# A change to a kernel

A Trainium2 kernel in raw Bass. Each change is traced through the code before it is run; then its result is given, and at the end why.

## The inputs

From the reference program:

~~~python
D_MODEL = 1024
BATCH = 1
SEQ = 512
DEPTH = 1
HEAD_DIM = 64
H_NSA = 4
H_DIL = 6
H_SB = 6
DIL_PAIRS = ((128, 1), (512, 4), (2048, 16))
N_DIL_GROUPS = len(DIL_PAIRS)
H_PER_DIL = H_DIL // N_DIL_GROUPS
CMP_LEN = 32
CMP_STRIDE = 16
CMP_HIDDEN = 128
SEL_BLOCK = 64
SEL_TOPK = 16
WIN_NSA = 512
Q_BLOCK = 128
D_FF = 4 * D_MODEL
N_SOFTMAX_HEADS = H_NSA + H_DIL
RMS_EPS = 1e-6
NEG_INF = -1e30
FORCE_BONUS = 1e4
NSA_Q_W = H_NSA * HEAD_DIM
NSA_KV_W = 6 * HEAD_DIM
NSA_GATE_W = 3 * H_NSA
DIL_W = 3 * H_DIL * HEAD_DIM
SB_W = 3 * H_SB * HEAD_DIM
D_PROJ = NSA_Q_W + NSA_KV_W + NSA_GATE_W + DIL_W + SB_W
PROJ_SPLITS = (NSA_Q_W, NSA_Q_W + NSA_KV_W, NSA_Q_W + NSA_KV_W + NSA_GATE_W,
               NSA_Q_W + NSA_KV_W + NSA_GATE_W + DIL_W)
D_CAT = (H_NSA + H_PER_DIL + H_SB) * HEAD_DIM
DEPTH_2 = 2
CHUNK = 64
N_MIXERS = 2
RWKV_HEAD = 64
RWKV_HEADS = D_MODEL // RWKV_HEAD
DECAY_LORA = 64
AAA_LORA = 64
MV_LORA = 32
GATE_LORA = 160
GN_EPS = 64e-5
CONV_WIDTH = 31
def setup_inputs(seed=0):
    out = dict(first_inputs(seed))
    for name, value in second_inputs(seed + 1).items():
        if name != "x":
            out[name + "_2"] = value
    return out
def setup_inputs(seed=0):
    import zlib
    import numpy as np
    out = dict(_drawn_inputs(seed))
    spreads = {}
    factors = {'norm_mix': 3.493,
     'qk_gain_nsa': 8.0,
     'qk_gain_dil': 8.0,
     'cmp_pe': 2.995,
     'mem_norm_g_2': 8.0,
     'norm_xattn_g_2': 8.0,
     'rwkv_w1_2': 3.434,
     'rwkv_w2_2': 3.43,
     'rwkv_ln_g_2': 3.316,
     'rwkv_ln_b_2': 8.0,
     'conv_b_in_2': 7.59,
     'conv_dw_b_2': 4.285,
     'conv_ln_g_2': 2.875,
     'conv_ln_b_2': 8.0,
     'conv_b_out_2': 5.16}
    for name, (base, spread) in spreads.items():
        noise = np.random.default_rng([zlib.crc32(name.encode()), seed]).standard_normal(out[name].shape)
        drawn = base * np.exp(spread * noise) if base else spread * noise
        out[name] = jnp.asarray(drawn.astype(out[name].dtype))
    for name, factor in factors.items():
        out[name] = (out[name] * factor).astype(out[name].dtype)
    return out
~~~

## The kernel

This version passes the check below. Parts that the changes do not touch are left out, as marked.

~~~python
from contextlib import ExitStack
import numpy as np
import concourse.bass as bass
from concourse import mybir
F32 = mybir.dt.float32
F32R = mybir.dt.float32r
ACT = mybir.ActivationFunctionType
ALU = mybir.AluOpType
AX = mybir.AxisListType
P = 128
T = 512
D = 1024
KD = D // P
# ... lines 14 to 43 left out
CONST_SIZES = [("ident", 128), ("blockones", 128), ("negtri", 128), ("m4", 512), ("cum", 129), ("own", 2 * HEAD_TILES - 2 + 64),
               ("fan_scale", 1), ("fan_bias", 1),
               ("dist", 4 * 512), ("dist_cmp", 4 * 32),
               ("fan", HEAD_TILES * P), ("pick", 4 * HEAD_TILES - 2), ("spread", HEAD_TILES * P)]
CST = {}
_at = 0
for _n, _s in CONST_SIZES:
    CST[_n] = _at
    _at += _s
N_CONST = _at
N_KEEP = CST["dist"]
class Signal:
    def __init__(self, nc, name):
        self.sem = nc.alloc_semaphore(name)
# ... lines 58 to 62 left out
        self.sem, self.base = signal.sem, signal.base
# ... lines 64 to 75 left out
class Core:
    def __init__(self, nc):
# ... lines 78 to 80 left out
        self.chunk = 0
# ... lines 82 to 107 left out
    def cst(self, name, w):
        return self.consts[:, CST[name]:CST[name] + w]
# ... lines 110 to 118 left out
class Start:
    EPS = [1e-6, 64e-6, 64e-5, 1e-5, 1.0]
    def __init__(self, k, a, hs, st):
# ... lines 122 to 124 left out
        self.vecs, self.consts, self.made = k.marks("vecs_landed", "consts_landed", "made")
# ... lines 126 to 129 left out
        self.handed = self.marks[3]
# ... lines 131 to 144 left out
    def scalar(self, act):
# ... lines 146 to 148 left out
        act.dma_start(k.consts[:, :], self.a["consts"][:, 0:N_KEEP]).then_inc(self.consts.sem, 16)
# ... lines 150 to 160 left out
        act.wait_ge(self.consts.sem, self.consts(16))
# ... lines 162 to 194 left out
def open_ring(k, arena, n_chunks):
# ... lines 196 to 199 left out
    k.first, k.limit = k.chunk, k.chunk + n_chunks
# ... lines 201 to 219 left out
class Linear:
    def __init__(self, k, m_tiles, kt, src, act=None, vector=None, pool=None, width=T, feed=None, unroll=False,
# ... lines 222 to 230 left out
        self.marks = k.marks("chunk_used", "bank_free", "weights_hi", "weights_lo", "fed")
# ... lines 232 to 235 left out
        self.chunk, self.c0 = k.chunk, k.chunk - k.first
        self.n_split = min(N, k.limit - k.chunk - AHEAD)
        self.lead = k.lead
        self.n_load = min(N, k.limit - k.chunk - self.lead)
        self.ending = self.n_split < N
        self.raw, self.w, self.slots = k.raw, k.w, k.slots()
        k.chunk += N
# ... lines 243 to 249 left out
        if feed is not None:
            k.advance(kt, "fed")
    def sync(self, sp):
        used, free, hi_r, lo_r, fed = self.marks
        lead = self.lead
        def load(i, j):
# ... lines 256 to 260 left out
            at = self.chunk + j + lead
# ... lines 262 to 270 left out
    def tensor(self, pe):
        k, src, kt, per, width = self.k, self.src, self.kt, self.per, self.width
        used, free, hi_r, lo_r, fed = self.marks
# ... lines 274 to 293 left out
        for i in range(self.n_groups) if by_tile else passes(
# ... lines 295 to 297 left out
            if first_group and self.feed is not None:
                assert per == 1
                for q in range(kt):
                    pe.wait_ge(fed.sem, fed(q + 1))
# ... lines 302 to 350 left out
    def split_hi(self, e, i, n):
        used, free, hi_r, lo_r, fed = self.marks
# ... lines 353 to 357 left out
    def split_lo(self, e, i, n):
        used, free, hi_r, lo_r, fed = self.marks
# ... lines 360 to 363 left out
        used, through = self.marks[0], (m + 1) * self.kt
# ... lines 365 to 380 left out
    def scalar(self, e):
        k, per = self.k, self.per
        used, free, hi_r, lo_r, fed = self.marks
# ... lines 384 to 391 left out
        if self.norm:
# ... lines 393 to 395 left out
            e.activation(k.root[:, :], k.ps[:, 4 - self.bank, :], ACT.Sqrt, scale=1.0 / D, bias=k.bias[1e-6]
# ... lines 397 to 403 left out
    def gpsimd(self, e):
        k, per = self.k, self.per
        used, free, hi_r, lo_r, fed = self.marks
# ... lines 407 to 466 left out
class ClosingTile:
# ... lines 468 to 495 left out
    def sums(self, pe, h):
        product, added, squared, summed, root, inverse, spread = self.closing
# ... lines 498 to 502 left out
    def spreads(self, pe, h):
        k, (product, added, squared, summed, root, inverse, spread) = self.k, self.closing
# ... lines 505 to 507 left out
        mm.then_inc(spread.sem, 1)
# ... lines 509 to 519 left out
    def squares(self, act):
        k, (product, added, squared, summed, root, inverse, spread) = self.k, self.closing
        act.wait_ge(self.last.added.sem, self.last.added(KD - 2))
        for h in range(2):
# ... lines 524 to 526 left out
            act.activation(k.root[:, 2 * h:2 * h + 2], k.ps[:, 4 + 2 * h:6 + 2 * h, 0], ACT.Sqrt, scale=1.0 / D,
# ... lines 528 to 544 left out
    def wait_spread(self, e, h):
        spread = self.closing[6]
        e.wait_ge(spread.sem, spread(h + 1))
# ... lines 548 to 550 left out
def residual(k, kt, src, tmp, per=1, bias=None, squares=True, gain=None, feed=None, early=None, bank=0, ready=None, prev=None,
# ... lines 552 to 610 left out
    stage.handed = lo_r
# ... lines 612 to 621 left out
        self.sp, self.at, self.gw, self.valid = tile("sb_sp", 2, 1280), tile("sb_at", 2, 1280), tile("gates_w", KD, 12), \
# ... lines 623 to 635 left out
        return Linear(self.k, N_PROJ, KD, hs, act=self.in_scalar, vector=self.in_vector, pool=self.in_pool,
                      fill=self.in_tensor, unroll=True, norm=True, ready=ready)
    def wait(self, e, name, n):
        e.wait_ge(self.s[name].sem, self.s[name](n))
    def done(self, ins, name, n=1):
        ins.then_inc(self.s[name].sem, n)
# ... lines 642 to 829 left out
def prepare_mixers(k, a, pr, vt, far, kc, vc):
# ... lines 831 to 833 left out
    tr, te, sq_r, ss_r, rt_r, inv_r, sp_r, nr, picked = k.sig(
        "transposed", "transposed_out", "squared", "heads_summed", "root", "inverse", "spread", "normed", "picks_loaded")
# ... lines 836 to 839 left out
    with k.tile("hn_sq", [P, 4, T], F32) as sq, k.tile("hn_rt", [P, 2, T], F32) as rt, \
# ... lines 841 to 845 left out
        def _(sp):
            c = CST["fan"]
            sp.dma_start(pos[:, :], a["cmp_pe"]).then_inc(placed.sem, 16)
            sp.dma_start(w1[:, :, :], a["cmp_w1"]).then_inc(ld.sem, 16)
            sp.dma_start(far[:, c - N_KEEP:], a["consts"][:, c:CST["pick"]]).then_inc(picked.sem, 16)
            sp.dma_start(w2[:, :], a["cmp_w2"]).then_inc(w2_ld.sem, 16)
            sp.dma_start(far[:, 0:c - N_KEEP], a["consts"][:, N_KEEP:c]).then_inc(k.sig("distances_loaded").sem, 16)
        @block.tensor
        def _(pe):
# ... lines 855 to 861 left out
            for t in range(n):
# ... lines 863 to 865 left out
                c, o = CST["own"] + 2 * HEAD_TILES - 2 - t // 2 * 2, 64 * (t % 2)
                pe.matmul(k.ps[o:o + 64, 0, :], k.consts[:, c:c + 64], sq[:, t % 4, :], start=(t < 2), stop=(t >= n - 2)
# ... lines 868 to 879 left out
            for t in range(n):
# ... lines 881 to 884 left out
                c = CST["fan"] - N_KEEP + t * P
# ... lines 886 to 1191 left out
def first_block(k, a):
    nc = k.nc
    with ExitStack() as outer:
# ... lines 1195 to 1197 left out
        with ExitStack() as mixers:
# ... lines 1199 to 1203 left out
            with ExitStack() as st:
# ... lines 1205 to 1207 left out
                run(k, start, projection.linear(hs, start.handed), projection)
                k.retire(*(f"x{m}_landed" for m in range(KD)))
            far = tile(mixers, "dist", CST["pick"] - N_KEEP)
# ... lines 1211 to 1229 left out
        up_down = mlp(k, room, hid, tmp, w_out.handed, recurrence.load)
# ... lines 1231 to 1255 left out
        stages.append(Linear(k, half, KD, k.ahead, act=act, vector=vector, norm=(n == 0), bank=4, prev=KD,
                             ready=ready if n == 0 else None))
# ... lines 1258 to 1263 left out
class Feed:
    def __init__(self, rec, i, whole, before=None):
        self.k, self.rec, self.i, self.whole, self.before = rec.k, rec, i, whole, before
        self.n = whole.shape[1]
        self.marks = rec.k.marks("mix_based", "mix_made", "fed_hi", "fed")
        self.handed = self.marks[3]
        rec.k.advance(KD, "mix_based", "mix_made", "fed_hi", "fed")
    def base(self, act, m):
        based, made, hi, fed = self.marks
        rec = self.rec
        rec.wait(act, "h_made", m + 1)
        if m >= self.n:
            act.wait_ge(fed.sem, fed(m - self.n + 1))
        act.activation(self.whole[:, m % self.n, :], rec.h[:, m, :], ACT.Copy, scale=rec.keep(self.i, m)).then_inc(based.sem, 1)
    def mix(self, v, m):
        based, made, hi, fed = self.marks
# ... lines 1280 to 1283 left out
    def rounded(self, act, m):
        based, made, hi, fed = self.marks
# ... lines 1286 to 1289 left out
    def rest(self, v, m):
        based, made, hi, fed = self.marks
        v.wait_ge(hi.sem, hi(m + 1))
        v.tensor_tensor(self.rec.xs.lo[:, m, :], self.whole[:, m % self.n, :], as_float(self.rec.xs.hi[:, m, :]), ALU.subtract
                        ).then_inc(fed.sem, 1)
# ... lines 1295 to 1373 left out
            self.feed.mix(v, m)
            if m:
                self.feed.rest(v, m - 1)
        self.feed.rest(v, KD - 1)
class Recurrence:
    C = NB
    MID = 64
    ORDER = (0, 4, 1, 5, 2, 6, 3, 7)
    SOON = 5
    def __init__(self, k, a, low):
        self.k, self.a = k, a
        at = lambda kb: Arena(k, low + 1024 * kb)
        self.xs = at(32).split("xs", KD, T)
        self.h, self.vv = at(64).tile("h", KD, T), at(64).tile("vv", KD, T)
        self.RA, self.decay = at(80).tile("RA", 2, KD, T), at(80).tile("decay", KD, NB, P)
        self.K, self.first = at(112).tile("K", KD, T), at(112).tile("xm_first", KD, T)
        self.rate, self.mixes = at(128).tile("rate", KD, T), at(128).tile("mixes", 6, T)
        s = at(144)
        self.inner_g, self.rt = s.tile("inner_g", 2, T), s.tile("kk_rt", T)
        self.sm, self.omka, self.keeps = s.tile("sm", KD, 12), s.tile("one_minus_ka", KD), s.tile("one_minus_mu", 48)
        self.picks = s.tile("picks", 4 * HEAD_TILES - 2)
        s = at(151)
        self.lora_a = at(151).tile("lora_a", KD, 288)
        self.xm, self.sq, self.wb = s.tile("xm", 4, T), s.tile("sqk", 2, T), s.tile("lora_b", 2, D)
        self.xm_last = at(151).tile("xm_last", 6, T)
        self.inner_w, self.inner_a, self.spread = s.tile("inner_w", T), s.tile("inner_a", T), s.tile("spread", D)
        assert s.at <= k.nc.sbuf_usable_end // 64 * 64
        s = at(163)
        self.E, self.Em, self.t0 = s.tile("E", 2, NB, P + 1), s.tile("Em", 2, NB, P + 1), at(172).tile("t0", T)
        s = at(151)
        self.outer, self.Ta, self.Tb = s.tile("outer", 2, 256), s.tile("Ta", 8, 64), s.tile("Tb", 8, 64)
        self.bonus = s.tile("bonus_rows", T)
        self.q0, self.q1, self.q2, self.q3 = (s.tile(n, 32, 32) for n in ("blocks0", "blocks1", "blocks2", "blocks3"))
        self.Tt = s.tile("Tt", 8, P)
        late = Arena(k, low)
        self.U, self.U64, self.X = late.tile("U", 8, P), late.tile("U64", 8, 64), late.tile("X", NB, P)
        self.M, self.MR = late.tile("M", 8, 3, P), late.tile("MR", 2, 8, P)
        self.AT, self.KT, self.VT, self.BT = late.tile("AT", NB, P), late.tile("KT", NB, P), late.tile("VT", NB, P), \
            late.tile("BT", 2, NB, P)
        self.G = late.tile("G", 2, NB, P)
        self.S, self.Ss, self.Spc, self.SA = late.tile("S", P), late.tile("Ss", 2, P), late.tile("Spc", P), \
            late.tile("SA", 2, P)
        self.wide = late.tile("spread_late", D)
        self.turned = (self.q1, self.q2), (late.tile("blocks4", 32, 32), late.tile("blocks5", 32, 32))
        assert late.at <= low + 64 * 1024
        self.m = {n: k.marks(n) for n in (
            "lora_loaded", "lora_based", "lora_mixed", "mix_used", "lora_inner", "h_made", "constant_made",
            "heads_summed", "kk_root", "kk_inverse", "rate_sums", "rates", "rate_gains",
            "decay_sums", "decays", "key_gained", "bonus_in", "bonus_sums", "bonus_kept", "spread_sums", "bonus_out",
            "cumulated", "grown", "spread", "key_normed", "vec", "small", "early_products", "gathered", "zeroed", "solve",
# ... lines 1424 to 1430 stand in the diff
    def wait(self, e, name, n):
        e.wait_ge(self.m[name].sem, self.m[name](n))
    def done(self, ins, name, n=1):
        ins.then_inc(self.m[name].sem, n)
    def half(self, hh):
        return slice(64 * hh, 64 * hh + 64)
    def chunk(self, i):
        return slice(i * P, (i + 1) * P)
    def keep(self, i, m):
        return self.keeps[:, 8 * i + m:8 * i + m + 1]
    def load(self, e):
        for dst, src in ((self.lora_a[:, :, :], self.a["lora_a"]), (self.wb[0:65, :, :], self.a["lora_b"][0:65, 0:2, :]),
                         (self.picks[:, :], self.a["consts"][:, CST["pick"]:CST["spread"]]),
                         (self.spread[0:2 * KD, :], self.a["consts"][0:2 * KD, CST["spread"]:CST["spread"] + D])):
            self.done(e.dma_start(dst, src), "lora_loaded", 16)
    def build(self, last):
        k = self.k
        used, self.free = k.marks("chunk_used", "bank_free")
        self.feed_k = Feed(self, 2, self.first)
        inputs = MixInputs(self, self.feed_k, last)
        self.k_used, self.k_free = k.marks("chunk_used", "bank_free")
        keys = Linear(k, KD, KD, self.xs, act=self.keys_scalar, vector=self.keys_vector, ready=self.feed_k.handed,
                      fill=self.keys_tensor, release=True, unroll=True)
        self.feed_r = Feed(self, 0, self.xm, keys)
        self.r_used, self.r_free = k.marks("chunk_used", "bank_free")
        queries = Linear(k, KD, KD, self.xs, act=self.queries_scalar, vector=self.queries_vector, pool=self.queries_pool,
                         ready=self.feed_r.handed, fill=self.queries_tensor, release=True, unroll=True, middle=self.queries_middle)
        self.feed_v = Feed(self, 3, self.xm_last, queries)
        self.v_used, self.v_free = k.marks("chunk_used", "bank_free")
        values = Linear(k, KD, KD, self.xs, act=self.values_scalar, vector=self.values_vector, middle=self.values_middle, ready=self.feed_v.handed,
                        fill=self.values_tensor, unroll=True)
# ... lines 1462 to 1468 stand in the diff
            feed.base(act, t - KD + 1 + feed.n)
        if t == KD - 1:
            feed.rounded(act, 0)
            for m in range(1, KD - 1):
                feed.rounded(act, m)
                if m - 1 + feed.n < KD:
                    feed.base(act, m - 1 + feed.n)
    def next_vector(self, v, feed, t):
        if 0 <= t - KD + 1 + feed.n < feed.n:
            feed.mix(v, t - KD + 1 + feed.n)
        if t == KD - 1:
            feed.rest(v, 0)
            for m in range(1, KD):
                feed.rest(v, m)
                if m - 1 + feed.n < KD:
                    feed.mix(v, m - 1 + feed.n)
    def heads_sum(self, pe, m):
        c = HEAD_TILES * 2 - 2 - 2 * m
        pe.wait_ge(self.k_free.sem, self.k_free(m + 1 + RING))
        self.done(pe.matmul(self.k.ps[0:2 * KD, 7, :], self.picks[:, c:c + 2 * KD], self.sq[:, m % 2, :], start=(m == 0),
                            stop=(m == KD - 1)), "heads_summed")
    def keys_tensor(self, pe, t):
        k, wait, done = self.k, self.wait, self.done
        if t == 0:
            wait(pe, "lora_inner", 4)
        else:
            wait(pe, "rates", t)
        done(pe.matmul(k.ps[:, 4, :], self.wb[0:64, 1, t * P:(t + 1) * P], self.inner_a[0:64, :], start=True, stop=True),
             "rate_sums")
        if t:
            wait(pe, "decays", t)
        for i in range(NB):
            mm = pe.matmul(k.ps[:, 5, self.chunk(i)], self.inner_w[0:65, self.chunk(i)], self.wb[0:65, 0, t * P:(t + 1) * P],
                           start=True, stop=True)
        done(mm, "decay_sums")
        if t:
            self.heads_sum(pe, t - 1)
    def keys_scalar(self, act, i, j):
        k, wait, done = self.k, self.wait, self.done
        t = 4 * i + j
        self.next_scalar(act, self.feed_r, t)
        act.wait_ge(self.k_used.sem, self.k_used(t + 1))
        act.activation(self.RA[:, 1, t, :], k.ps[:, j, :], ACT.Copy)
        if t >= 2:
            wait(act, "heads_summed", t - 1)
        act.activation(self.sq[:, t % 2, :], k.ps[:, j, :], ACT.Square, scale=k.vec("k_k", t)).then_inc(self.k_free.sem, 1)
        if t == KD - 1:
            self.feed_r.rounded(act, t)
        if t == 0:
            fed = self.feed_k.handed
            act.wait_ge(fed.sem, fed(KD))
# ... lines 1520 to 1535 left out
    def spread_tensor(self, pe, p):
# ... lines 1537 to 1540 left out
        self.done(pe.matmul(self.k.ps[:, 6, :], self.spread[0:2 * KD, self.chunk(p)], self.rt[0:2 * KD, :], start=True,
                            stop=True), "spread")
    def bonus_tensor(self, pe, p):
        c = HEAD_TILES * 2 - 2 - 2 * p
        self.wait(pe, "bonus_in", p + 1)
        self.done(pe.matmul(self.k.ps[0:2 * KD, 7, :], self.picks[:, c:c + 2 * KD], self.t0[:, :], start=(p == 0),
                            stop=(p == KD - 1)), "bonus_sums")
    def queries_middle(self, pe, t):
        if t == 1:
            self.cumulate(pe, 1)
        if t:
            self.spread_tensor(pe, t - 1)
    def cumulate(self, pe, p):
        k = self.k
        if p:
            self.wait(pe, "grown", 2 * p)
        for i in range(NB):
            mm = pe.matmul(k.ps[:, 4 + i // 2, (i % 2) * (P + 1):(i % 2 + 1) * (P + 1)], self.decay[:, p, i, :],
                           k.cst("cum", P + 1), start=True, stop=True)
        self.done(mm, "cumulated")
    def queries_tensor(self, pe, t):
        if t == 0:
            self.heads_sum(pe, KD - 1)
            self.wait(pe, "rates", KD)
            self.wait(pe, "decays", KD)
            self.cumulate(pe, 0)
        elif t + 1 < KD:
            self.cumulate(pe, t + 1)
        if t == KD - 1:
            self.early_products(pe, 0)
        elif t:
            self.bonus_tensor(pe, t - 1)
    def grow(self, act, p):
        k, wait, done = self.k, self.wait, self.done
        wait(act, "cumulated", p + 1)
        if p >= 2:
            wait(act, "vec", 4 * p - 4)
            wait(act, "small", 3 * p - 3)
        for out, sign in ((self.Em, 1.0), (self.E, -1.0)):
            done(act.activation(out[:, p % 2, :, :].rearrange("p (a b) t -> p a (b t)", a=2), k.ps[:, 4:6, 0:2 * (P + 1)],
                                ACT.Exp, scale=sign * DECAY), "grown")
    def queries_scalar(self, act, i, j):
        k, wait, done = self.k, self.wait, self.done
        t, rows = 4 * i + j, 2 * KD
        if t == 0:
            wait(act, "heads_summed", KD)
            done(act.activation(self.rt[0:rows, :], k.ps[0:rows, 7, :], ACT.Sqrt), "kk_root")
            self.grow(act, 0)
        self.next_scalar(act, self.feed_v, t)
        if t == KD - 1:
            self.feed_v.rounded(act, t)
        else:
            self.grow(act, t + 1)
# ... lines 1594 to 1599 stand in the diff
        wait, done = self.wait, self.done
        sm, E, Em = self.sm[:, p, :], self.E[:, p % 2], self.Em[:, p % 2]
        wait(g, "grown", 2 * p + 2)
        done(g.tensor_copy(sm[:, 0:4], Em[:, :, 0]), "small")
        done(g.tensor_copy(sm[:, 8:12], E[:, :, P]), "small")
        done(g.tensor_tensor(sm[:, 4:8], Em[:, :, 0], E[:, :, P], ALU.mult), "small")
    def queries_vector(self, v, i, j):
        t, rows = 4 * i + j, 2 * KD
        if t == 0:
            self.key_gain(v, KD - 1)
            self.wait(v, "kk_root", 1)
            self.done(v.tensor_scalar(self.rt[0:rows, :], self.rt[0:rows, :], 1e-12, None, ALU.max), "kk_inverse")
            self.wait(v, "kk_inverse", 1)
            self.done(v.reciprocal(self.rt[0:rows, :], self.rt[0:rows, :]), "kk_inverse")
        self.next_vector(v, self.feed_v, t)
        if t:
            self.scaled_vectors(v, t - 1)
    def scaled_vectors(self, v, p):
        k, wait, done = self.k, self.wait, self.done
        E, Em, r = self.E[:, p % 2], self.Em[:, p % 2], k.ps[:, p % 4, :]
        cut = lambda t: t.rearrange("p (c t) -> p c t", c=NB)
        R_, A_, K_, B_ = self.RA[:, 0, p, :], self.RA[:, 1, p, :], self.K[:, p, :], self.rate[:, p, :]
        v.wait_ge(self.r_used.sem, self.r_used(p + 1))
        wait(v, "key_gained", p + 1)
        if p:
            wait(v, "bonus_sums", p)
        done(v.scalar_tensor_tensor(self.t0[:, :], r, k.vec("r_k", p), K_, ALU.mult, ALU.mult), "bonus_in")
        wait(v, "spread", p + 1)
        done(v.scalar_tensor_tensor(A_, A_, k.vec("k_k", p), k.ps[:, 6, :], ALU.mult, ALU.mult), "key_normed")
        wait(v, "grown", 2 * p + 2)
        v.tensor_tensor(cut(R_), cut(r), E[:, :, 1:P + 1], ALU.mult).then_inc(self.r_free.sem, 1)
        wait(v, "bonus_in", p + 1)
        done(v.tensor_tensor(cut(K_), cut(K_), Em[:, :, 1:P + 1], ALU.mult), "vec")
        wait(v, "key_normed", p + 1)
        done(v.tensor_tensor(B_, A_, B_, ALU.mult), "vec")
        wait(v, "vec", 4 * p + 2)
        done(v.scalar_tensor_tensor(cut(A_), cut(A_), -1.0, E[:, :, 0:P], ALU.mult, ALU.mult), "vec")
        done(v.tensor_tensor(cut(B_), cut(B_), Em[:, :, 1:P + 1], ALU.mult), "vec")
    def values_middle(self, pe, t):
        if t == 1:
            self.spread_tensor(pe, KD - 1)
        for p in ((), (2,), (), (5,), (7,), (), (), ())[t]:
            self.early_products(pe, p)
    def values_vector(self, v, i, j):
        if i == 0 and j == 0:
            self.scaled_vectors(v, KD - 1)
    def values_tensor(self, pe, t):
        if t < 2:
            self.bonus_tensor(pe, KD - 2 + t)
        if t == 2:
            self.wait(pe, "vec", 4 * KD - 3)
        for p in ((1,), (3,), (4,), (6,), (), (), (), ())[t]:
            self.early_products(pe, p)
    def early_products(self, pe, p):
        k, wait = self.k, self.wait
        if p == 0:
            wait(pe, "grown", 2 * KD)
        else:
            wait(pe, "gathered", 4 * p)
        wait(pe, "vec", 4 * p + 4)
        for q in self.ORDER:
            i, o = q % NB, self.half(q // NB)
            mm = pe.matmul(k.ps[:, 4 + q // NB, self.chunk(i)], self.rate[o, p, self.chunk(i)],
                           self.RA[o, 1, p, self.chunk(i)], start=True, stop=True)
        self.done(mm, "early_products")
    def gather(self, act, p):
        k = self.k
        blocks = self.q0 if p < 4 else self.q3
        at = slice(8 * (p % 4), 8 * (p % 4) + 8)
        self.wait(act, "early_products", p + 1)
        if p == 4:
            self.wait(act, "vec", 4 * KD)
            self.wait(act, "small", 3 * KD)
        for g in range(4):
            s = slice(32 * g, 32 * g + 32)
            self.done(act.activation(blocks[s, :, at].rearrange("p t u -> p u t"),
                                     k.ps[s, 4:6, :].rearrange("p b (u t) -> p (b u) t", u=4)[:, :, s], ACT.Copy),
                      "gathered")
    def values_scalar(self, act, i, j):
        k, wait, done = self.k, self.wait, self.done
        t = 4 * i + j
        if t == 0:
            fed = self.feed_v.handed
            act.wait_ge(fed.sem, fed(KD))
        for p in ((0,), (2,), (), (5,), (7,), (), (), ())[t]:
            self.gather(act, p)
        act.wait_ge(self.v_used.sem, self.v_used(t + 1))
        act.activation(self.vv[:, t, :], k.ps[:, j, :], ACT.Copy).then_inc(self.v_free.sem, 1)
# ... lines 1688 to 1693 stand in the diff
        wait, done = self.wait, self.done
        base = 67 * batch
        blocks, n, x = (self.q0, self.q1, self.q0) if batch == 0 else (self.q3, self.q0, self.q3)
        if batch:
            wait(v, "solve", 67)
        wait(v, "gathered", 16 * batch + 16)
        done(v.transpose(n[:, :, :], blocks[:, :, :]), "solve")
        wait(v, "solve", base + 1)
        done(v.memset(x[:, :, :], 0.0), "solve")
        wait(v, "solve", base + 2)
        done(v.memset(x[:, :, :].rearrange("p a b -> p (a b)")[:, 0:1024:33], 1.0), "solve")
        yield
        for s in range(31):
            rows, cols = 31 - s, s + 1
            tmp = self.outer[:, s % 2, 0:rows * cols].rearrange("p (a b) -> p a b", a=rows)
            wait(v, "solve", base + 3 + 2 * s)
            done(v.tensor_tensor(tmp, n[:, s + 1:32, s].unsqueeze(2).to_broadcast([P, rows, cols]),
                                 x[:, s, 0:cols].unsqueeze(1).to_broadcast([P, rows, cols]), ALU.mult), "solve")
            wait(v, "solve", base + 4 + 2 * s)
            done(v.tensor_tensor(x[:, s + 1:32, 0:cols], x[:, s + 1:32, 0:cols], tmp, ALU.add), "solve")
            if s < 30:
                yield
        wait(v, "solve", base + 65)
        if batch:
            v.wait_ge(self.v_used.sem, self.v_used(KD))
        turned, straight = self.turned[batch]
        done(v.transpose(turned[:, :, :], x[:, :, :]), "solve")
        done(v.transpose(straight[:, :, :], x[:, :, :].rearrange("p t s -> p s t")), "solve")
        yield
    def place(self, g, p):
        wait, done = self.wait, self.done
        wait(g, "solve", 67 * (p // 4) + 67)
        if p:
            wait(g, "sa_seed", p)
            wait(g, "g_sums", p)
        turned, straight = self.turned[p // 4]
        at = slice(8 * (p % 4), 8 * (p % 4) + 8)
        for b in range(4):
            s = slice(32 * b, 32 * b + 32)
            done(g.tensor_copy(self.Tt[s, :, s], turned[s, :, at].rearrange("p t u -> p u t")), "placed")
        for b, (dst, c) in enumerate(((self.Ta, 0), (self.Tb, 32), (self.Ta, 32))):
            s = slice(32 * b, 32 * b + 32)
            done(g.tensor_copy(dst[s, :, c:c + 32], straight[s, :, at].rearrange("p t u -> p u t")), "placed")
        done(g.tensor_copy(self.Tb[0:32, :, 0:32], straight[0:32, :, at].rearrange("p t u -> p u t")), "placed")
    def tokens_tensor(self, pe, p):
        k, wait, done = self.k, self.wait, self.done
        if p == 0:
            wait(pe, "gathered", 4 * KD)
            wait(pe, "bonus_kept", 1)
            pe.wait_ge(self.v_free.sem, self.v_free(KD + RING))
# ... lines 1744 to 1750 left out
        for n, src in enumerate((self.RA[:, 1, p, :], self.rate[:, p, :], self.K[:, p, :], self.vv[:, p, :])):
            for i in range(NB):
                mm = pe.transpose(k.ps[:, 3 + n, self.chunk(i)], src[:, self.chunk(i)], k.ident)
            done(mm, "by_token")
    def tokens_scalar(self, act, p):
        k, wait, done = self.k, self.wait, self.done
# ... lines 1757 to 1770 left out
    def products_tensor(self, pe, p, n):
        k, wait, done = self.k, self.wait, self.done
# ... lines 1773 to 1781 left out
        ra = self.RA[o, :, p, self.chunk(i)]
        pe.matmul(bank[:, 0:256], self.rate[o, p, self.chunk(i)], ra, start=True, stop=True)
        done(pe.matmul(bank[:, 256:512], self.K[o, p, self.chunk(i)], ra, start=True, stop=True), "products")
    def products_vector(self, v, p, n):
        k, wait, done = self.k, self.wait, self.done
# ... lines 1787 to 1791 left out
        if p >= 2 and n == 0:
            wait(v, "y_sums", 4 * (p - 1))
# ... lines 1794 to 1803 left out
        k, wait, done = self.k, self.wait, self.done
# ... lines 1805 to 1815 left out
        k, wait, done = self.k, self.wait, self.done
# ... lines 1817 to 1825 left out
        k, wait, done = self.k, self.wait, self.done
# ... lines 1827 to 1837 left out
        k, wait, done = self.k, self.wait, self.done
# ... lines 1839 to 1845 left out
        k, wait, done = self.k, self.wait, self.done
# ... lines 1847 to 1852 left out
    def g_tensor(self, pe, p):
        k, wait, done = self.k, self.wait, self.done
        wait(pe, "t64_taken", p + 1)
        for q in self.ORDER:
            i, o = q % NB, self.half(q // NB)
            mm = pe.matmul(k.ps[o, 7, self.chunk(i)], self.AT[:, i, o], self.Tt[:, q, :], start=True, stop=True)
        done(mm, "g_sums")
    def seed_kv(self, pe, p):
        k, wait, done = self.k, self.wait, self.done
        if p:
            wait(pe, "state_made", 6 * p)
        wait(pe, "by_token_taken", 4 * p + 4)
        for i in range(NB - 1):
            mm = pe.matmul(k.ps[:, 1, self.chunk(i)], self.KT[:, i, :], self.VT[:, i, :], start=(i == 0), stop=False,
                           skip_group_check=True)
        done(mm, "kv_seed")
    def seed_sa(self, pe, p):
        k, wait, done = self.k, self.wait, self.done
# ... lines 1871 to 1879 left out
    def seed_y(self, pe, p):
        k, wait, done = self.k, self.wait, self.done
        if p:
            wait(pe, "y_taken", p)
        for q in self.ORDER:
            i, o = q % NB, self.half(q // NB)
            mm = pe.matmul(k.ps[o, 2, self.chunk(i)], self.VT[:, i, o], self.M[:, q, 1, :], start=(i == 0), stop=False,
                           skip_group_check=True)
        done(mm, "y_seed")
    def sa_tensor(self, pe, p, i):
        k, wait, done = self.k, self.wait, self.done
        wait(pe, "state_made", 6 * p + 2 * i)
        wait(pe, "g_taken", 4 * p + 4)
        done(pe.matmul(k.ps[:, 0, self.chunk(i)], self.G[:, p % 2, i, :], self.S[:, :], start=False, stop=True,
                       skip_group_check=True), "sa_sums")
    def state_tensor(self, pe, p, i):
        k, wait, done = self.k, self.wait, self.done
        wait(pe, "sa_made", NB * p + i + 1)
        done(pe.matmul(k.ps[:, 1, self.chunk(i)], self.BT[:, p % 2, i, :], self.SA[:, i % 2, :], start=False, stop=True,
                       skip_group_check=True), "state_sums")
    def y_tensor(self, pe, p, i):
        k, wait, done = self.k, self.wait, self.done
        wait(pe, "sa_made", NB * p + i + 1)
        if i:
            wait(pe, "state_scaled", 3 * p + i)
            pe.matmul(k.ps[:, 2, self.chunk(i)], self.Ss[:, i % 2, :], self.RA[:, 0, p, self.chunk(i)], start=False,
                      stop=False, skip_group_check=True)
        for hh in range(2):
            o = self.half(hh)
            mm = pe.matmul(k.ps[o, 2, self.chunk(i)], self.SA[:, i % 2, o], self.MR[:, p % 2, NB * hh + i, :], start=False,
                           stop=True, skip_group_check=True)
        done(mm, "y_sums")
    def state_vector(self, v, p, i):
        k, wait, done = self.k, self.wait, self.done
        sm = self.sm[:, p, :]
        wait(v, "state_sums", 3 * p + i + 1)
        for hh in range(2):
            o = self.half(hh)
            n = k.ps[o, 1, i * P + 64 * hh:i * P + 64 * hh + 64]
            if i == 0:
# ... lines 1920 to 1922 left out
                else:
                    wait(v, "state_zeroed", 1)
# ... lines 1925 to 1930 left out
    def scaled_vector(self, v, p, i):
        wait, done = self.wait, self.done
# ... lines 1933 to 1937 left out
        if n >= 2:
            wait(v, "y_sums", n - 1)
        done(v.tensor_scalar(self.Ss[:, i % 2, :], self.S[:, :], sm[:, i:i + 1], None, ALU.mult), "state_scaled")
    def sa_vector(self, v, p, i):
        k, wait, done = self.k, self.wait, self.done
# ... lines 1943 to 1947 left out
        if n >= 2:
            wait(v, "y_sums", n - 1)
        done(v.tensor_copy(self.SA[:, i % 2, :], k.ps[:, 0, self.chunk(i)]), "sa_made")
    def u32_scalar(self, act, p):
        k, wait, done = self.k, self.wait, self.done
        wait(act, "u32", p + 1)
        wait(act, "zeroed", 4)
        if p:
            wait(act, "t32", p)
        sums = k.ps[:, 6, :].rearrange("p (u t) -> p u t", u=8)
        for r, c in ((32, 0), (96, 32)):
            done(act.activation(self.U[r:r + 32, :, 2 * c:2 * c + 32], sums[r:r + 32, :, c:c + 32], ACT.Copy), "u32_taken")
    def ak_v_scalar(self, act, p):
        k, wait, done = self.k, self.wait, self.done
        wait(act, "ak_v", p + 1)
        if p:
            wait(act, "sa_seed", p)
        done(act.activation(self.X[:, :, :], k.ps[:, 5, :].rearrange("p (c t) -> p c t", c=NB), ACT.Copy), "ak_v_taken")
    def t32_scalar(self, act, p):
        k, wait, done = self.k, self.wait, self.done
        wait(act, "l32", p + 1)
        wait(act, "placed", 8 * p + 8)
        done(act.activation(self.Tb[32:64, :, 0:32], k.ps[32:64, 7, :].rearrange("p (u t) -> p u t", u=8)[:, :, 0:32],
                            ACT.Copy), "l32_taken")
        wait(act, "t32", p + 1)
        for r in (0, 64):
            done(act.activation(self.Tt[r:r + 32, :, r + 32:r + 64].rearrange("p (b u) t -> p b u t", b=2),
                                k.ps[r:r + 32, 3:5, :].rearrange("p b (u t) -> p b u t", u=4)[:, :, :, r + 32:r + 64],
                                ACT.Copy), "t32_taken")
    def u64_scalar(self, act, p):
        k, wait, done = self.k, self.wait, self.done
        wait(act, "u64", p + 1)
        if p:
            wait(act, "t64", p)
        done(act.activation(self.U64[64:128, :, :], k.ps[64:128, 5, :].rearrange("p (u t) -> p u t", u=8), ACT.Copy),
             "u64_taken")
    def t64_scalar(self, act, p):
        k, wait, done = self.k, self.wait, self.done
        wait(act, "t64", p + 1)
        done(act.activation(self.Tt[0:64, :, 64:128], k.ps[0:64, 6, :].rearrange("p (u t) -> p u t", u=8), ACT.Copy),
             "t64_taken")
    def g_scalar(self, act, p):
        k, wait, done = self.k, self.wait, self.done
        wait(act, "g_sums", p + 1)
        if p >= 2:
            wait(act, "sa_sums", 3 * (p - 1))
        for i in range(NB):
            done(act.activation(self.G[:, p % 2, i, :], k.ps[:, 7, self.chunk(i)], ACT.Copy, scale=self.sm[:, p, i:i + 1]),
                 "g_taken")
    def y_scalar(self, act, p):
        k, wait, done = self.k, self.wait, self.done
        wait(act, "y_sums", 4 * p + 4)
        done(act.activation(self.RA[:, 0, p, :], k.ps[:, 2, :], ACT.Copy), "y_taken")
    def spread_late(self, pe, p):
        k, wait, done = self.k, self.wait, self.done
# ... lines 2003 to 2009 stand in the diff
        self.done(v.tensor_tensor(self.vv[:, p, :], self.vv[:, p, :], self.k.ps[:, 3, :], ALU.mult), "bonus_out")
    def tensor(self, pe):
        self.tokens_tensor(pe, 0)
        for q in range(8):
            self.products_tensor(pe, 0, q)
        self.u32_tensor(pe, 0, 0, self.SOON)
        self.ak_v_tensor(pe, 0, 0, self.SOON)
        self.u32_tensor(pe, 0, self.SOON, 8)
        self.ak_v_tensor(pe, 0, self.SOON, 8)
        self.seed_kv(pe, 0)
        self.t32_tensor(pe, 0)
        self.u64_tensor(pe, 0)
        self.spread_late(pe, 0)
        self.t64_tensor(pe, 0)
        self.g_tensor(pe, 0)
        self.seed_sa(pe, 0)
        self.seed_y(pe, 0)
        for p in range(KD):
            n, more = p + 1, p + 1 < KD
            self.state_tensor(pe, p, 0)
            if more:
                self.tokens_tensor(pe, n)
            self.y_tensor(pe, p, 0)
            self.sa_tensor(pe, p, 1)
            if more:
                for q in range(4):
                    self.products_tensor(pe, n, q)
            self.state_tensor(pe, p, 1)
            if more:
                for q in range(4, 8):
                    self.products_tensor(pe, n, q)
            self.sa_tensor(pe, p, 2)
            self.y_tensor(pe, p, 1)
            if more:
                self.u32_tensor(pe, n, 0, self.SOON)
                self.ak_v_tensor(pe, n, 0, self.SOON)
            self.state_tensor(pe, p, 2)
            if more:
                self.u32_tensor(pe, n, self.SOON, 8)
                self.ak_v_tensor(pe, n, self.SOON, 8)
            self.sa_tensor(pe, p, 3)
            if more:
                self.t32_tensor(pe, n)
# ... lines 2053 to 2063 stand in the diff
    def scalar(self, act):
        self.tokens_scalar(act, 0)
        self.u32_scalar(act, 0)
        self.ak_v_scalar(act, 0)
        self.t32_scalar(act, 0)
        self.u64_scalar(act, 0)
        self.t64_scalar(act, 0)
        self.g_scalar(act, 0)
        for p in range(KD):
            n, more = p + 1, p + 1 < KD
            if more:
                self.tokens_scalar(act, n)
                self.u32_scalar(act, n)
                self.ak_v_scalar(act, n)
                self.t32_scalar(act, n)
                self.u64_scalar(act, n)
            self.y_scalar(act, p)
            if more:
                self.t64_scalar(act, n)
                self.g_scalar(act, n)
    def gpsimd(self, g):
        fed = self.feed_v.handed
        g.wait_ge(fed.sem, fed(KD))
        self.wait(g, "key_normed", KD)
        for t in (self.Tt, self.Ta, self.Tb):
            self.done(g.memset(t[:, :, :], 0.0), "zeroed")
        self.wait(g, "zeroed", 3)
        self.place(g, 0)
        g.wait_ge(self.v_used.sem, self.v_used(KD))
        self.wait(g, "placed", 8)
        self.done(g.memset(self.U[:, :, :], 0.0), "zeroed")
        for p in range(KD):
            if p:
                self.place(g, p)
    def vector(self, v):
        self.wait(v, "small", 3 * KD)
        self.wait(v, "vec", 4 * KD)
        for _ in self.solve_steps(v, 0):
            pass
        steps = self.solve_steps(v, 1)
        v.wait_ge(self.v_used.sem, self.v_used(KD))
        self.done(v.memset(self.S[:, :], 0.0), "state_zeroed")
        for q in range(8):
            self.products_vector(v, 0, q)
        for q in range(self.SOON, 8):
            self.queries_vector_mask(v, 0, q)
        self.bonus_vector(v, 0)
        def some(p, count):
            for _ in range(count if p < 3 else 0):
                next(steps, None)
# ... lines 2114 to 2140 left out
class GroupNorm:
    def __init__(self, k, a, recurrence, z, mem, sq, ms, room):
        self.k, self.a, self.z, self.mem, self.sqm, self.ms = k, a, z, mem, sq, ms
        self.y, self.bonus, self.inner = recurrence.RA[:, 0], recurrence.vv, recurrence.inner_g
        self.wb, self.picks = room.tile("gwb", 2, D), room.tile("gpick", -(-(N_CONST - CST["pick"]) // 8) * 8)
# ... lines 2146 to 2148 left out
        self.memory = k.marks("squared", "summed", "root", "inverse", "normed", "fed_hi", "fed")
        self.loaded = k.marks("lora_loaded", "memory_loaded")
        self.splits = k.marks("weights_hi", "weights_lo")
        self.handed, self.fed = self.marks[12], self.memory[6]
# ... lines 2153 to 2155 left out
        k.advance(KD, "gn_mean", "gn_centred", "gn_squared", "gn_summed", "gn_spread", "lora_out", "gn_scaled", "gn_shifted",
                  "gn_done", "z_hi", "z_lo", "squared", "normed", "fed_hi", "fed")
# ... lines 2158 to 2160 left out
    def sync(self, sp):
# ... lines 2162 to 2165 left out
        sp.dma_start(self.picks[:, 0:N_CONST - CST["pick"]], a["consts"][:, CST["pick"]:N_CONST]).then_inc(ld.sem, 16)
# ... lines 2167 to 2180 left out
    def tensor(self, pe):
        k, y, rows = self.k, self.y, 2 * KD
        me, ce, sq, va, rt, iv, sp_r, go, n1, n2, nd, zh, zl = self.marks
        squared, summed, root, inverse, normed, hi, fed = self.memory
# ... lines 2185 to 2189 left out
        def variance(m):
            pe.wait_ge(sq.sem, sq(m + 1))
            c = CST["own"] + HEAD_TILES * 2 - 2 - 2 * m
            pe.matmul(k.ps[0:rows, 2, :], k.consts[:, c:c + rows], self.sqt[:, m % 2, :], start=(m == 0),
# ... lines 2194 to 2206 left out
    def fill(self, pe, t):
# ... lines 2208 to 2213 left out
        if 1 <= t <= KD:
            if t >= 2:
                pe.wait_ge(n1.sem, n1(t - 1))
            c = CST["spread"] - CST["pick"] + (t - 1) * P
            pe.matmul(k.ps[:, 4, :], self.picks[0:rows, c:c + P], self.rtt[0:rows, 1, :], start=True, stop=True
                      ).then_inc(sp_r.sem, 1)
    def scalar(self, act):
        k, y, rows = self.k, self.y, 2 * KD
        me, ce, sq, va, rt, iv, sp_r, go, n1, n2, nd, zh, zl = self.marks
        squared, summed, root, inverse, normed, hi, fed = self.memory
# ... lines 2224 to 2244 left out
        act.activation(k.root[:, 0:MEM], k.ps[:, 4, 0:MEM], ACT.Sqrt, scale=1.0 / D, bias=k.bias[1e-6]).then_inc(root.sem, 1)
# ... lines 2246 to 2266 left out
    def vector(self, v):
        k, y, rows = self.k, self.y, 2 * KD
        me, ce, sq, va, rt, iv, sp_r, go, n1, n2, nd, zh, zl = self.marks
        squared, summed, root, inverse, normed, hi, fed = self.memory
# ... lines 2271 to 2276 left out
        def memory_rest(m):
            v.wait_ge(hi.sem, hi(m + 1))
            v.tensor_tensor(self.ms.lo[:, m, :], self.mem[:, m, :], as_float(self.ms.hi[:, m, :]), ALU.subtract
                            ).then_inc(fed.sem, 1)
# ... lines 2281 to 2289 left out
        def shift(m):
            v.wait_ge(n1.sem, n1(m + 1))
            v.scalar_tensor_tensor(y[:, m, :], y[:, m, :], k.vec("ln_b", m), self.bonus[:, m, :], ALU.add, ALU.add
# ... lines 2293 to 2334 left out
class Attention:
    U = 16
    def __init__(self, k, km, vt, at):
# ... lines 2338 to 2343 left out
        self.handed = self.marks[9]
# ... lines 2345 to 2357 left out
        return Linear(k, KD, KD, k.ahead, vector=vector, act=act, fill=self.tensor_step, norm=True, bank=4, unroll=True,
                      ready=ready, prev=KD)
# ... lines 2360 to 2452 left out
class Conformer:
    PAIR_OPS = 2 * (TAPS - PE_TAPS)
    BOUNDS = (0, 0, 12, 34, 48, 70, 96, 118, 140)
    def __init__(self, k, at, top, ready, prev):
# ... lines 2457 to 2465 left out
        self.norm = k.marks("gn_mean", "gn_centred", "gn_squared", "gn_var", "gn_root", "gn_inverse", "gn_scaled",
                            "gn_shifted", "fed_hi", "fed")
        self.handed = self.norm[9]
# ... lines 2469 to 2475 left out
        k.advance(KD, "gn_centred", "gn_squared", "gn_scaled", "gn_shifted", "fed_hi", "fed")
# ... lines 2477 to 2565 left out
    def memory_vector(self, v, i, j):
# ... lines 2567 to 2569 left out
        me, ce, sq, va, rt, iv, n1, n2, hi, fed = self.norm
        self.taps_vector(v, self.BOUNDS[KD], 4 * self.PAIR_OPS)
        v.wait_ge(me.sem, me(1))
        for m in range(KD):
            v.scalar_tensor_tensor(y[:, m, :], k.ps[:, 0, :], -1.0 / D, y[:, m, :], ALU.mult, ALU.add).then_inc(ce.sem, 1)
# ... lines 2575 to 2577 left out
        def rest(m):
            v.wait_ge(hi.sem, hi(m + 1))
            v.tensor_tensor(self.out.lo[:, m, :], y[:, m, :], as_float(self.out.hi[:, m, :]), ALU.subtract
                            ).then_inc(fed.sem, 1)
# ... lines 2582 to 2588 left out
    def memory_scalar(self, act, i, j):
        k, y, m = self.k, self.y, 4 * i + j
        me, ce, sq, va, rt, iv, n1, n2, hi, fed = self.norm
# ... lines 2592 to 2598 left out
        if m == 14:
            act.wait_ge(va.sem, va(1))
            act.activation(self.rt[:, :], k.ps[:, 1, :], ACT.Sqrt, scale=1.0 / D, bias=k.bias[1e-5]).then_inc(rt.sem, 1)
# ... lines 2602 to 2615 left out
    before = 0
# ... lines 2617 to 2705 left out
def second_block(k, a, recurrence, result):
# ... lines 2707 to 2712 left out
    k.lead, k.first, k.limit = RING + AHEAD, k.chunk, k.n_chunks
# ... lines 2714 to 2717 left out
    ms, km, vt = at(32).split("ms", KD, MEM), at(48).tile("km", KD, MEM), at(56).tile("vt", 2, D)
# ... lines 2719 to 2728 left out
    kv = Linear(k, 2 * KD, KD, ms, act=keys_scalar, width=MEM, ready=gn.fed, fill=gn.fill, unroll=True)
    out = residual(k, KD, z, tmp, gain="xattn0", ready=gn.handed, prev=0, fill=keys.turn, early=keys.turned)
    stages = [gn, kv, out]
    for layer in range(2):
        attention = Attention(k, km, vt, at)
        q = attention.queries(out.handed)
        os_ = residual(k, KD, attention.out, tmp, gain=f"ffn{layer}", ready=attention.handed, prev=KD)
        ffn = conv_ffn(k, layer, at, tmp, os_.handed, gain="mix1" if layer == 0 else None,
# ... lines 2737 to 2740 left out
        conformer = Conformer(k, at, top, ffn[-1].handed, KD)
        again = MemoryKeys(k, km, vt, turned)
        kv = conformer.memory(again, ms)
        out = residual(k, KD, conformer.out, tmp, bias="cb_out", gain="xattn1", ready=conformer.handed, prev=2 * KD,
# ... lines 2745 to 2748 left out
def build(nc, a, out):
# ... lines 2750 to 2754 left out
    k.root = nc.alloc_sbuf_tensor("root", [P, T], F32)
    k.vecs = nc.alloc_sbuf_tensor("vecs", [P, N_VEC], F32)
    k.consts = nc.alloc_sbuf_tensor("consts", [P, N_KEEP], F32)
# ... lines 2758 to 2760 left out
    k.ps = nc.alloc_psum_tensor("ps", [P, 8, 512], F32)
# ... lines 2762 to 2784 left out
def layout(i):
# ... lines 2786 to 2818 left out
    lora_b = np.zeros((4, P, D), lora_a.dtype)
# ... lines 2820 to 2823 left out
    return {
        "x": act(n["x"][0]), "mem": act(n["mem_2"][0]), "wall": wall,
        "vecs": np.ascontiguousarray(np.concatenate([vecs[m] for m, _ in VEC_SIZES], axis=1)),
        "consts": constants(), "valid": (np.arange(P)[:, None] >= 31).astype(np.float32),
# ... lines 2828 to 2834 left out
def constants():
# ... lines 2836 to 2851 left out
    c["spread"] = np.concatenate([(p == 2 * m + q // 64) for m in range(HEAD_TILES)], axis=1)
# ... lines 2853 to 2857 left out
def kernel(**inputs):
# ... lines 2859 to 2869 left out
    return np.ascontiguousarray(y.transpose(2, 1, 0)).reshape(1, T, D)
~~~

## The check

Each version is built for the chip and then run in the instruction-level simulator with its race detector on. The run must end, and the outputs must be finite and agree with the reference within bounds. A version can fail by a data race, a semaphore race, a deadlock, NaN or inf, wrong values, a read of memory that it has not written, or a refusal by the build. The simulator fills memory that was never written with NaN and refuses most reads of bytes that still belong to an earlier tile.

## Change 1, to the kernel above

~~~diff
--- before.py
+++ after.py
@@ -1424,7 +1424,8 @@
             "placed", "by_token", "by_token_taken", "products", "masked", "ak_v", "ak_v_taken", "u32", "u32_taken",
             "t32", "t32_taken", "l32", "l32_taken", "u64", "u64_taken", "t64", "t64_taken", "g_sums", "g_taken",
             "sa_seed", "kv_seed", "y_seed", "sa_sums", "sa_made", "state_sums", "state_made", "state_scaled", "state_kept",
-            "state_zeroed", "y_sums", "y_taken", "spread_loaded")}
+            "state_zeroed", "y_sums", "y_taken", "spread_loaded",
+            "bonus_cleared")}
         k.advance(64, "lora_loaded")
         k.advance(KD, "spread")
         k.advance(4, "zeroed")
@@ -1462,7 +1463,7 @@
         self.stages = inputs, keys, queries, values, self
     def sync(self, sp):
         sp.wait_ge(self.v_used.sem, self.v_used(KD))
-        self.done(sp.dma_start(self.wide[0:2 * KD, :], self.a["consts"][0:2 * KD, CST["spread"]:CST["spread"] + D]),
+        self.done(sp.dma_start(self.wide[:, :], self.a["consts"][:, CST["spread"]:CST["spread"] + D]),
                   "spread_loaded", 16)
     def next_scalar(self, act, feed, t):
         if 0 <= t - KD + 1 + feed.n < feed.n:
@@ -1594,6 +1595,8 @@
     def queries_pool(self, g, i, j):
         wait, done = self.wait, self.done
         t = 4 * i + j
+        if t == 0:
+            done(g.memset(self.bonus[:, :], 0.0), "bonus_cleared")
         for p in (0, 1) if t == 0 else (t + 1,) if t + 1 < KD else ():
             self.small(g, p)
     def small(self, g, p):
@@ -1688,6 +1691,7 @@
         for p in ((1,), (3,), (4,), (6,), (), (), (), ())[t]:
             if p == 4:
                 wait(act, "bonus_sums", KD)
+                wait(act, "bonus_cleared", 1)
                 done(act.activation(self.bonus[0:2 * KD, :], k.ps[0:2 * KD, 7, :], ACT.Copy), "bonus_kept")
             self.gather(act, p)
     def solve_steps(self, v, batch):
@@ -2003,7 +2007,7 @@
         wait(pe, "t32_taken", 2 * p + 2)
         wait(pe, "bonus_kept", 1)
         wait(pe, "spread_loaded", 16)
-        done(pe.matmul(k.ps[:, 3, :], self.wide[0:2 * KD, self.chunk(p)], self.bonus[0:2 * KD, :], start=True, stop=True),
+        done(pe.matmul(k.ps[:, 3, :], self.wide[:, self.chunk(p)], self.bonus[:, :], start=True, stop=True),
              "spread_sums")
     def bonus_vector(self, v, p):
         self.wait(v, "spread_sums", p + 1)
@@ -2053,11 +2057,11 @@
             self.y_tensor(pe, p, 2)
             if more:
                 self.u64_tensor(pe, n)
-                self.seed_kv(pe, n)
+                self.spread_late(pe, n)
             self.y_tensor(pe, p, 3)
             if more:
                 self.t64_tensor(pe, n)
-                self.spread_late(pe, n)
+                self.seed_kv(pe, n)
                 self.g_tensor(pe, n)
                 self.seed_sa(pe, n)
                 self.seed_y(pe, n)
~~~

### Trace

1. The hunks, in order:
   - New mark name "bonus_cleared".
   - `sync`: the DMA into `self.wide` covers 128 rows instead of 16.
   - `queries_pool`, t == 0: a Pool memset of all of `self.bonus`, signalling "bonus_cleared".
   - `values_scalar`, p == 4: waits for that mark before the copy into `bonus[0:16]`.
   - `spread_late`: the matmul contracts over 128 rows; output is still bank 3.
   - Main loop: `spread_late(n)` moves before `y_tensor(p, 3)`, and `seed_kv(n)` moves after `t64_tensor(n)`.

2. Semaphore. `done` adds one increment and `wait(act, "bonus_cleared", 1)` needs one. `queries_pool` runs before the values stage, so the count is reachable.

3. `wide`. In KiB of `late`: U 4, U64 2, X 2, M 12, MR 8, AT/KT/VT 6, BT 4, G 4, S/Ss/Spc/SA 3, total 45. `wide` is at 45 to 49, inside the `xs` range 32 to 64. The other late tiles have their own columns. The DMA waits `self.v_used(KD)`, the last matmul use of `xs`, so the extra rows are covered by the same wait. `constants` builds `(p == 2 * m + q // 64)`, so rows 16 to 127 are zeros, and the PE waits `spread_loaded` 16.

4. Where `bonus` lies. From 151: `outer` 2 KiB (151-153), `Ta` 2 (153-155), `Tb` 2 (155-157), `bonus` 2 (157-159). On the same base, `xm` has 4 slots of 2 KiB, so slot 3 is 157-159. `xm_last` has 6 slots, and its slot 3 is also 157-159. `lora_a`, 9 KiB, is there earlier too.

5. Do the zeros survive? `feed_v` uses `xm_last` with n = 6. `next_scalar` in the queries stage calls `base` with m = t - 1 for t = 1 to 6, so at t = 4 ACT writes slot 3 over the memset. Rows 16 to 127 of `bonus` then hold mixed activations. They are finite and meet zero weights in `wide`, so the sum is unchanged; the lost zeros alone do no harm.

6. Is the memset ordered before that t = 4 write? `grow(2)` at t = 1 waits `small` 3, which follows the memset on Pool. Each Q7 core works its own partitions in order, and `small` covers them all. So ACT comes later, on that side.

7. Is the memset ordered after the previous users of 157-159? `feed_r` is `Feed(self, 0, self.xm, keys)`, n = 4. In the keys stage, `base` for m = 3 is issued at t = 6, and m = 7 takes slot 3 again at t = 7. The last reader is `rest(v, 7)`, which loads `self.whole[:, 3, :]` and signals `fed` 8. `next_vector` issues it at keys t = 7, and it needs `hi` 8 from `feed_r.rounded(act, 7)`, itself issued after the keys tile 7 copies that wait `k_used(8)`.

8. What holds Pool there? The memset is the first statement of the callback and has no wait. The wait on "grown" is in `small`, behind it. `grown` 2 would not prove `fed` 8 in any case, unless through queries products. The body of `Linear.gpsimd` is left out; it may wait on weights or `chunk_used`. Keys chunk use would not suffice, since `rest(v, 7)` follows `k_used(8)`. Other callbacks write their own `r_used` and `v_used` waits (`scaled_vectors`, `values_scalar`), so the caller evidently does not supply the current tile's use. `keys` has no pool callback.

9. So Pool may clear 157-159 while ACT writes `xm` slot 3 by `base`, VectorE mixes into it, or ACT and VectorE read it for `xs`. By contrast, `Recurrence.gpsimd` clears `Ta` and `Tb`, in the same region, only after waiting `fed(KD)` and `key_normed`. The new memset carries nothing like it. The Trainium skill's architecture page states that engines run in parallel and synchronize only through semaphores.

10. Reordering. `spread_late(n)` waits `t32_taken` 2n + 2; ACT makes it from `t32_tensor(n)`, issued earlier. Bank 3 is past the t32 read by that wait. `seed_kv(n)` opens bank 1 after `state_made` 6n; its other wait is `by_token_taken` 4n + 4. `t64` needs `u64_taken`, from `u64_tensor(n)`, issued before. No cycle shows in the printed lines.

11. Weighing: the widened DMA and matmul and the moved calls close. The memset on `xm` slot 3 is unordered with the feed of the queries input. A race detector would meet it before any value comparison; if hidden, it would corrupt values. The unseen Pool body leaves some doubt. The forecast is a data race.

Verdict before the run: it fails with a data race (chance of passing: 10 in 100).

### Result

The version failed with a data race.

~~~text
RaceCondition: Single-core race (core 0)
WRITE(bonus_rows_68_3664) without proper synchronization with prior op READ(xm_55_3651) which is DVE instruction #521, but this WRITE is only synchronized with DVE instructions through #518.
Prior Instruction I-9681 : DVE TensorTensor wait:S[fed_hi]>=16 out=[dt.float32r@xs_lo_39_3635_set+3584:[[4096, 128], [1, 512]]] in=[dt.float32@xm_55_3651_set+1536:[[2048, 128], [1, 512]], dt.float32@xs_hi_38_3634_set+3584:[[4096, 128], [1, 512]]] op=AluOpType.subtract  update:S[fed]++1
Current Instruction I-9052 :  PL Memset out=[dt.float32@bonus_rows_68_3664_set:[[512, 128], [1, 512]]] mode=Const constant=0  update:S[bonus_cleared]++1
~~~

## Trying a fix

Steps 7 to 9 found it: I-9052 clears `bonus` while I-9681, which signals `fed` after `fed_hi` 16, reads `xm` slot 3. The clear must also follow step 5's `xm_last` slot 3 write, so it belongs after `feed_v`'s `fed(KD)`; VectorE reaches that point before the values stage.

~~~diff
--- before.py
+++ after.py
@@ -1596,6 +1596,4 @@
         wait, done = self.wait, self.done
         t = 4 * i + j
-        if t == 0:
-            done(g.memset(self.bonus[:, :], 0.0), "bonus_cleared")
         for p in (0, 1) if t == 0 else (t + 1,) if t + 1 < KD else ():
             self.small(g, p)
@@ -1646,4 +1644,7 @@
     def values_vector(self, v, i, j):
         if i == 0 and j == 0:
+            fed = self.feed_v.handed
+            v.wait_ge(fed.sem, fed(KD))
+            self.done(v.memset(self.bonus[:, :], 0.0), "bonus_cleared")
             self.scaled_vectors(v, KD - 1)
     def values_tensor(self, pe, t):
~~~

The wait puts the memset behind every access to `xm` and `xm_last` slot 3, so the zeros survive until ACT copies rows 0 to 15. VectorE itself makes that count earlier, so the wait adds no cycle. `bonus_cleared` still rises once, before ACT needs it at values tile 2. No space changes. The remaining risk is a second fault in the widened DMA or the moved `seed_kv`, where some waits are left out; it looks moderate to small. Chance of passing: 85 in 100.

The patched version passed the check.

The run confirms that, in the simulator, a clear after `feed_v`'s last `fed` count removes the race and that the widened matmul and the moved calls pass with it; the patched version was not run on a chip. The patch cures the fault. It gives up the clear on Pool, which moves to VectorE, and keeps the rest of the change. The move of `seed_kv` was not tested alone, so it is not proven separately.

## Why change 1 failed

What decides the case is the rule that step 9 takes from the Trainium skill: engines run in parallel and synchronize only through semaphores, so a write to overlaid bytes must be ordered after the last read of them by another engine. Before the change, the first write to `bonus` was ACT's copy in `values_scalar`, issued after that callback had waited for `feed_v`'s `fed(KD)` at tile 0.

A chip could be harmed: an early memset would put zeros into `xs.lo`'s subtraction. That is not run.

The trace in hindsight. The forecast was right. Steps 7 and 8 decided it: slot 3's last reader is `rest(v, 7)`, and the memset has no wait. Step 9's wider list, "while ACT writes `xm` slot 3 by `base`", is not what was reported; only the Vector read is. It was also too wide. `next_vector` ends with `rest` for m = 5, 6 and 7, so if #521 is `rest(v, 7)`, #518 is the mix for m = 7. The message counts that mix as synchronized, so VectorE's mix was not open to the memset; nor was the `base` before it, if the left-out lines of `mix` wait for it. The message leaves open whether ACT's read by `rounded` was ordered.

Step 8 left open what the left-out Pool body of `Linear` waits for; the result settles that it supplied no sufficient wait. Step 5's finding that the lost zeros meet zero weights is not tested by either run. Its conclusion that they "alone do no harm" overlooks the check's own rule: after `feed_v` writes these bytes through `xm_last`, rows 16 to 127 no longer hold what `bonus` wrote, and the simulator refuses a read of bytes that still belong to an earlier tile. The memset of the patched version comes after `feed_v` and avoids that too. Step 10's reordering stands unchanged in the patched version, which supports it in the simulator.

To carry over. When a memset is added to a tile that overlays an earlier stage's buffer, find the last readers and writers of those bytes and check that each is ordered before the memset: for another engine's access, by a wait in front of the memset that covers it, directly or through a chain of waits. Check also that no other stage writes the bytes between the memset and the read that relies on it.
